# A change to a kernel

A Trainium2 kernel in raw Bass. Each change is traced through the code before it is run; then its result is given, and at the end why.

## The inputs

From the reference program:

~~~python
D_MODEL = 1024
BATCH = 1
SEQ = 256
DEPTH = 1
DILATED_PATTERNS = ((128, 1), (512, 4), (2048, 16))
N_GROUPS = len(DILATED_PATTERNS)
HEADS_PER_GROUP = 4
N_HEADS_A = N_GROUPS * HEADS_PER_GROUP
HEAD_DIM = 128
QKV_WIDTH = N_HEADS_A * HEAD_DIM
ATTN_OUT = HEADS_PER_GROUP * HEAD_DIM
CONV_DIM = D_MODEL
CONV_WIDTH = 31
D_FF = 2816
FFN_CONV_WIDTH = 3
N_BUCKETS = 32
MAX_DISTANCE = 2048
IN_WIDTH = 3 * QKV_WIDTH + 2 * CONV_DIM + 2 * D_MODEL
RMS_EPS = 1e-6
LN_EPS = 1e-5
NEG_INF = -1e30
CHUNK = 64
Q_BLOCK = 128
D_A = D_MODEL // 2
N_A = 64
H_A = D_A // N_A
LORA_W = max(32, int(round(1.8 * D_A ** 0.5 / 32)) * 32)
LORA_A = max(32, int(round(1.8 * D_A ** 0.5 / 32)) * 32)
LORA_G = max(32, int(round(0.6 * D_A ** 0.8 / 32)) * 32)
LNX_EPS = 64e-5
D_B = D_MODEL // 2
HD_B = 64
H_B = D_B // HD_B
D_FF_2 = ((8 * D_MODEL // 3 + 255) // 256) * 256
SHIFT_COLS = 3 * D_A + LORA_W + LORA_A + LORA_G
FOX_COLS = 3 * D_B + H_B
_drawn_inputs = setup_inputs
def setup_inputs(seed=0):
    out = dict(first_inputs(seed))
    for name, value in second_inputs(seed + 1).items():
        if name != "x":
            out[name + "_2"] = value
    return out
def setup_inputs(seed=0):
    import zlib
    import numpy as np
    out = dict(_drawn_inputs(seed))
    spreads = {}
    factors = {'b_gate': 7.942,
     'conv_ln_b': 3.286,
     'ffn_conv_b': 3.199,
     'ffn1_norm_2': 4.361,
     'mix_norm_2': 3.067,
     'rwkv_w_up_2': 8.0,
     'rwkv_a0_2': 8.0,
     'rwkv_k_k_2': 53.776,
     'rwkv_k_a_2': 6.026,
     'rwkv_lnx_g_2': 33.593,
     'rwkv_lnx_b_2': 64.0,
     'fox_f_bias_2': 2.793,
     'fox_q_norm_2': 8.0,
     'fox_k_norm_2': 8.0,
     'ffn2_norm_2': 4.808}
    for name, (base, spread) in spreads.items():
        noise = np.random.default_rng([zlib.crc32(name.encode()), seed]).standard_normal(out[name].shape)
        drawn = base * np.exp(spread * noise) if base else spread * noise
        out[name] = __import__('jax').numpy.asarray(drawn.astype(out[name].dtype))
    for name, factor in factors.items():
        out[name] = (out[name] * factor).astype(out[name].dtype)
    return out
~~~

## The kernel

This version passes the check below. Parts that the changes do not touch are left out, as marked.

~~~python
import math
from contextlib import ExitStack
import numpy as np
import concourse.bass as bass
from concourse import mybir
F32 = mybir.dt.float32
F32R = mybir.dt.float32r
ALU = mybir.AluOpType
ACT = mybir.ActivationFunctionType
AX = mybir.AxisListType
P = 128
T = 256
TT = T // P
D = 1024
NT = D // P
# ... lines 16 to 39 left out
RING = 3
CW = 2048
# ... lines 42 to 61 left out
        self.count = {}
    def value(self, name):
        return self.count.get(name, 0)
    def one(self, name):
        self.count[name] = self.count.get(name, 0) + 1
        return 1
def block_pair(nc, inp, out, scratch, shifted):
    ctx = ExitStack()
    with ctx:
        S = Signals(nc, ctx)
        def sb(name, shape, dt=F32):
            return ctx.enter_context(nc.sbuf_tensor(name, shape, dt))
        bank = [ctx.enter_context(nc.psum_tensor(f"bank{b}", [P, 512], F32)) for b in range(8)]
        raw = [sb(f"w_raw{s}", [P, CW]) for s in range(RING)]
        w_hi = [sb(f"w_hi{s}", [P, CW], F32R) for s in range(RING)]
# ... lines 77 to 87 stand in the diff
        def region(at, *shape):
            n = int(np.prod(shape))
            assert at + n <= ARENA
            v = arena[:, at:at + n]
            if len(shape) == 2:
                v = v.rearrange("p (a b) -> p a b", a=shape[0])
            if len(shape) == 3:
                v = v.rearrange("p (a b c) -> p a b c", a=shape[0], b=shape[1])
            return v
        def flat(v):
            return v.rearrange("p a b -> p (a b)")
        def pairs(b):
            return bank[b][:, :].rearrange("p (m t) -> p m t", m=2)
        def over(v, n):
            return v[:, None, :].to_broadcast([P, n, v.shape[1]])
        rows, staged = {}, []
        def stage(name, group, row, ap, lo=0):
            rows[name] = group * P + row
            staged.append((group, row, lo, ap))
        at = 0
# ... lines 108 to 114 left out
        at = 0
# ... lines 116 to 128 left out
        at = 2 * P
# ... lines 130 to 138 left out
        def col(name, t=0, lo=0, hi=P):
            return par[lo:hi, rows[name] + t:rows[name] + t + 1]
# ... lines 141 to 170 left out
        A_WO = len(chunks)
        for r in range(4):
            add((row_chunk(inp["w_out"], r), 0))
        A_END = len(chunks)
# ... lines 175 to 201 left out
        ffn_at = {}
# ... lines 203 to 205 left out
        B0 = len(chunks)
# ... lines 207 to 223 left out
        for r in range(4):
            add((row_chunk(inp["w_out_2"], r), 0))
        ffn_at[2] = feed_forward(lambda i: gate_source(2, i), lambda i: val_source(2, i),
# ... lines 227 to 233 stand in the diff
            landed.append(used[n % RING])
        q_t, k_t = region(0, GROUPS * HPG, T), region(3072, GROUPS * HPG, T)
# ... lines 236 to 243 left out
        gate_c = sq[:, :, :].rearrange("p q (m t) -> p (q m) t", m=2)
        mixed_a = region(3072, NT, T)
# ... lines 246 to 260 stand in the diff
        r_s, k_s, v_s = region(6144, HT, T), region(7168, HT, T), region(8192, HT, T)
# ... lines 262 to 267 left out
        early = region(17414, HT, T)
# ... lines 269 to 277 left out
        late, late_sq = region(4096, HT, T), region(5120, HT, T)
# ... lines 279 to 287 left out
        for n in [*range(A_PA), *range(B0, B_RP)]:
# ... lines 289 to 294 stand in the diff
        LEVELS = 5
        FUNITS = HT * TT
# ... lines 297 to 341 left out
        def ar_part(k):
# ... lines 343 to 350 stand in the diff
                else:
                    by_columns(n, n % RING, bank_of[n], fresh=fresh, midway=midway)
# ... lines 353 to 369 left out
            def turn_factors(src, b):
                for t in range(HT):
                    for tt in range(TT):
# ... lines 373 to 380 stand in the diff
            for t in range(HT):
# ... lines 382 to 585 left out
            for n in range(B_FP, ffn_at[2]):
                if n < B_WO:
                    r = n - B_FP
                    pe.wait_ge(S["f_out_lo"], FUNITS)
                    by_rows(n, n % RING, 4, Y_hi, Y_lo, HT + 2 * r, r == 0, r == 1)
# ... lines 591 to 598 stand in the diff
                    done = name
                    a.activation(flat(dst[:, 8 * f:8 * f + 8, :]), bank[b + f][:, :], ACT.Copy).then_inc(
# ... lines 601 to 760 left out
            v.tensor_scalar(nabs, z, -1.0, None, ALU.mult).then_inc(S["dve_step"], told.one("dve_step"))
# ... lines 762 to 796 left out
            v.tensor_scalar(z, z, 0.0, None, ALU.min).then_inc(S["dve_step"], told.one("dve_step"))
            dve.wait_ge(S["dve_step"], told.value("dve_step"))
            v.tensor_tensor(nabs, nabs, z, ALU.subtract).then_inc(S["dve_step"], told.one("dve_step"))
# ... lines 800 to 806 left out
                v.tensor_tensor(o, o, bank[4 + f][:, :], ALU.mult).then_inc(S["dve_step"], told.one("dve_step"))
# ... lines 808 to 813 left out
            v.tensor_tensor(flat(k_s), flat(k_s), flat(early), ALU.mult).then_inc(S["dve_step"], told.one("dve_step"))
            dve.wait_ge(S["dve_step"], told.value("dve_step"))
            v.tensor_tensor(flat(rate), flat(rate), flat(kk), ALU.mult).then_inc(S["dve_step"], told.one("dve_step"))
# ... lines 817 to 892 left out
                    v.tensor_tensor(state_t, state_t, src, ALU.add).then_inc(S["dve_step"], told.one("dve_step"))
# ... lines 894 to 992 left out
                        v.tensor_tensor(o, o, pairs(p), ALU.mult).then_inc(S["dve_step"], told.one("dve_step"))
# ... lines 994 to 999 left out
                    v.tensor_tensor(gb, gb, pairs(4 + p), ALU.mult).then_inc(S["dve_step"], told.one("dve_step"))
# ... lines 1001 to 1009 left out
        def _(sp):
            told = Count()
            def load(n, slot, parts):
# ... lines 1013 to 1016 left out
                elif n >= RING:
                    sp.wait_ge(S["w_lo"], n - (BY_POOL + 2))
                for src, c0 in parts:
# ... lines 1020 to 1026 stand in the diff
            for group, row, lo, ap in staged:
                if group > 0:
# ... lines 1029 to 1036 stand in the diff
                    sp.dma_start(out[0, t * P:(t + 1) * P, 512 * h:512 * (h + 1)],
                                 out_t[:, t, 512 * h:512 * (h + 1)]).then_inc(S["out_stored"], 16)
            sp.wait_ge(S["out_stored"], 16 * 2 * TT)
# ... lines 1040 to 1082 left out
            def split(n):
                pool.wait_ge(S["w_hi"], n + 1)
                g.tensor_tensor(w_lo[n % RING][:, :], raw[n % RING][:, :], w_hi[n % RING][:, :].bitcast(F32),
                                ALU.subtract).then_inc(S["w_lo_pool"], told.one("w_lo_pool"))
# ... lines 1087 to 1115 left out
        def _(act):
# ... lines 1117 to 1119 left out
            def split(n):
                if n >= TOTAL:
                    return
                slot = n % RING
                act.wait_ge(S[f"w_landed{slot}"], landed[n])
                if n > 2:
                    act.wait_ge(S["chunk_used"], n - 2)
                a.activation(w_hi[slot][:, :], raw[slot][:, :], ACT.Copy).then_inc(S["w_hi"], told.one("w_hi"))
            def square(p, source):
# ... lines 1129 to 1170 stand in the diff
                    n, c = ap.shape
# ... lines 1172 to 1178 stand in the diff
                def taps(side, i, done):
                    for m in range(2):
                        a.activation(acc[:, side, m, :], u_t[:, side, m * T:m * T + T], ACT.Identity,
                                     bias=tap_bias(side, i, m), scale=tap(side, i, m, 2)).then_inc(
# ... lines 1183 to 1290 left out
            for n in range(A_PA, A_END):
# ... lines 1292 to 1300 left out
                if n == A_WO - 1 or n == A_WO:
                    for p in (0, 1) if n < A_WO else (2, 3):
                        act.wait_ge(S["mixed"], p + 1)
                        a.activation(X_hi[:, 2 * p:2 * p + 2, :], mixed_a[:, 2 * p:2 * p + 2, :], ACT.Copy).then_inc(
                            S["mixed_hi"], told.one("mixed_hi"))
# ... lines 1306 to 1337 stand in the diff
                slot = n % RING
                dve.wait_ge(S["w_hi"], n + 1)
# ... lines 1340 to 1346 stand in the diff
                    v.reciprocal(rcol[:, 0:2], rcol[:, 2:4]).then_inc(S["rcol"], told.one("rcol"))
                    dve.wait_ge(S["rcol"], told.value("rcol"))
                    c = 0
                v.tensor_scalar(diag[:, 0, :], ident[:], rcol[:, c:c + 1], None, ALU.mult).then_inc(
                    S["dve_step"], told.one("dve_step"))
# ... lines 1352 to 1363 stand in the diff
                state["rstd"] += 1
                state["spread"] += 1
            def out_bank(n, dst, other=None):
                b = bank_of[n]
                dve.wait_ge(S["chunk_used"], n + 1)
# ... lines 1369 to 1412 stand in the diff
                def convolve(side, i, done, ready):
                    dve.wait_ge(S[ready], i * 2 + 2)
# ... lines 1415 to 1445 left out
                def low_part(i):
                    dve.wait_ge(S["f_ready"], told.value("f_ready"))
                    dve.wait_ge(S["f_hi"], before + i + 1)
                    y = slice(2 * (i % 2), 2 * (i % 2) + 2)
                    v.tensor_tensor(flat(Y_lo[:, y, :]), f_t, flat(Y_hi[:, y, :]).bitcast(F32),
                                    ALU.subtract).then_inc(S["f_lo"], told.one("f_lo"))
# ... lines 1452 to 1469 left out
                product(FPAIRS - 1)
# ... lines 1471 to 1489 stand in the diff
            dve.wait_ge(S["par_ready"], told.value("par_ready"))
# ... lines 1491 to 1594 left out
            for n in range(A_PA, A_END):
# ... lines 1596 to 1600 left out
                if n == A_AO + 1:
                    dve.wait_ge(S["gate_a"], NT)
                    dve.wait_ge(S["chunk_used"], A_PB)
                    for p in range(4):
                        v.tensor_tensor(mixed_a[:, 2 * p:2 * p + 2, :], gate_a[:, 2 * p:2 * p + 2, :],
                                        pairs(4 + p), ALU.mult).then_inc(S["attn_gated"], told.one("attn_gated"))
                    dve.wait_ge(S["gate_c"], NT)
                if n == A_WO - 1 or n == A_WO:
# ... lines 1609 to 1615 stand in the diff
                        v.tensor_tensor(gc, gc, pairs(p), ALU.mult).then_inc(S["dve_step"], told.one("dve_step"))
# ... lines 1617 to 1619 left out
                    for p in ps:
                        mp = mixed_a[:, 2 * p:2 * p + 2, :]
                        dve.wait_ge(S["mixed_hi"], p + 1)
                        v.tensor_tensor(X_lo[:, 2 * p:2 * p + 2, :], mp, X_hi[:, 2 * p:2 * p + 2, :].bitcast(F32),
# ... lines 1624 to 1651 stand in the diff
                elif isinstance(n, int) and n < BY_POOL:
                    pe.wait_ge(S["w_lo_pool"], n)
                else:
                    pe.wait_ge(S["w_lo"], n - (BY_POOL - 1))
            def three(o, w, x3, start=False, stop=False):
                (wh, wl), (xh, xl) = w, x3
# ... lines 1658 to 1667 stand in the diff
                        midway()
                    for m in range(2):
                        c = k * 256 + m * P
                        mm = three(bank[b][:, m * T:m * T + T], (w_hi[slot][:, c:c + P], w_lo[slot][:, c:c + P]),
                                   (hi[:, k, :], lo[:, k, :]), start=k == 0 and m == 0, stop=k == NT - 1)
                mm.then_inc(S["chunk_used"], told.one("chunk_used"))
                if fresh:
                    state["xg"] += 1
            def by_tokens(n, slot, b):
                split_ready(n)
                for k in range(NT):
                    wh, wl = (w[slot][:, k * 256:k * 256 + 256] for w in (w_hi, w_lo))
                    for t in range(TT):
                        xh, xl = (h[:, k, t * P:(t + 1) * P] for h in (X_hi, X_lo))
# ... lines 1682 to 1688 stand in the diff
                    steps = [(k, 2 * p + m) for p in range(4) for k in range(2) for m in range(2)]
                for at, (k, o) in enumerate(steps):
                    c = k * D + o * P
                    mm = three(bank[first_bank + o // 2][:, o % 2 * T:o % 2 * T + T],
                               (w_hi[slot][:, c:c + P], w_lo[slot][:, c:c + P]), (hi[:, k0 + k, :], lo[:, k0 + k, :]),
# ... lines 1694 to 1719 stand in the diff
                pe.wait_ge(S["diagonals"], state["diagonals"])
                for t in range(TT):
                    mm = pe.matmul(bank[3][:, t * P:t * P + P], ones[:, :], diag[:, t, :], start=True, stop=True)
                mm.then_inc(S["spread"], told.one("spread"))
# ... lines 1724 to 1731 stand in the diff
                        pe.wait_ge(S["gate_read"], i + before)
                    by_columns(at + 2, (b0 + 2) % RING, 2 * (1 - parity))
                    if first and i == 0:
                        pe.wait_ge(S["rstd"], state["rstd"])
                    else:
# ... lines 1737 to 1760 stand in the diff
            for n in range(A_GA):
                b = bank_of[n]
# ... lines 1763 to 1779 stand in the diff
                                       stop=True)
# ... lines 1781 to 1834 left out
            for n in range(A_PA, A_END):
# ... lines 1836 to 1846 left out
                elif n < A_WO:
                    r = n - A_PB
                    pe.wait_ge(S["silu_lo"], 2 + r + 1)
                    by_rows(n, n % RING, 0, X_hi, X_lo, 4 + 2 * r, False, r == 1, final=r == 1)
# ... lines 1851 to 1877 stand in the diff
    import concourse.bacc as _bacc
# ... lines 1879 to 1893 left out
~~~

## The check

Each version is built for the chip and then run in the instruction-level simulator with its race detector on. The run must end, and the outputs must be finite and agree with the reference within bounds. A version can fail by a data race, a semaphore race, a deadlock, NaN or inf, wrong values, a read of memory that it has not written, or a refusal by the build. The simulator fills memory that was never written with NaN and refuses most reads of bytes that still belong to an earlier tile. The race detector takes semaphore waits and drains, with what follows from them, as order. Queue order serves between TensorE's matmuls and transposes, except in the row-tile case below; on another engine it does not order a compute instruction's write after an earlier compute instruction's read, whatever the distance. It also counts as data races, when nothing orders them, two engines on one PSUM bank and 32-partition quadrant, reads included; two matmuls from different row tiles of one tiling mode into one bank and quadrant; and two Pool instructions in which different Q7 cores both read or both write the same 16 partitions, the cores being counted from each operand's start partition. A wait on an engine's compute instruction covers its earlier compute instructions. Most reads of SBUF or PSUM bytes last written under another tensor's name are refused, padding included.

## Change 1, to the kernel above

~~~diff
--- before.py
+++ after.py
@@ -77,11 +77,12 @@
         w_lo = [sb(f"w_lo{s}", [P, CW], F32R) for s in range(RING)]
         X_hi, X_lo = sb("X_hi", [P, NT, T], F32R), sb("X_lo", [P, NT, T], F32R)
         Y_hi, Y_lo = sb("Y_hi", [P, NT, T], F32R), sb("Y_lo", [P, NT, T], F32R)
-        x = sb("x", [P, NT, T])
+        x = sb("x", [P, TT, D])
         sq = sb("sq", [P, 4, 512])
         ident, ones, head_ones = sb("ident", [P, P]), sb("ones", [P, P]), sb("head_ones", [P, P])
         par = sb("par", [P, 5 * P])
         eps = sb("eps", [P, 4])
+        stat = sb("stat", [P, 18])
         rcol, rstd, diag = sb("rcol", [P, 4]), sb("rstd", [P, T]), sb("diag", [P, TT, P])
         ARENA = 18700
         arena = sb("arena", [P, ARENA])
@@ -227,7 +228,8 @@
                                  lambda i: down_source(2, i))
         TOTAL = len(chunks)
         BY_POOL = A_GA
-        LAYER_ENDS = (A_WO, A_END, ffn_at[1], B0, ffn_at[2], TOTAL)
+        HALF_FIRST = (B0, ffn_at[2])
+        TOKEN_ENDS = (A_END, ffn_at[1], B0, ffn_at[2], TOTAL)
         landed, used = [], [0] * RING
         for n, parts in enumerate(chunks):
             used[n % RING] += 16 * len(parts)
@@ -246,15 +248,14 @@
         onehot = region(13568, T)
         table = region(13568 + 256, GROUPS, 384)
         heads = region(13568 + 1408, 16)
-        x_in = region(0, TT, D)
         par_in = region(2048, 5, P)
         u_t = region(0, 2, 2 * T)
         acc = region(1024, 2, 2, T)
         act_t, f_t = region(2048, 2 * T), region(2560, 2 * T)
-        xg = region(4096, NT, T)
+        token_gain = region(8192, D)
         out_t = region(6144, TT, D)
         glu = region(3072, 2, 2, 2 * T)
-        gained = region(6144, 4, 2 * T)
+        gained = region(6144, TT, D)
         ar = region(0, NCH * HT, 2 * CHUNK)
         bonus, g_out = region(2048, HT, T), region(3072, HT, T)
         b_dec, k_dec = region(4096, HT, T), region(5120, HT, T)
@@ -289,6 +290,10 @@
             bank_of[n] = n % 3
             times[n % 3] += 1
             reads[n] = times[n % 3]
+        def turned_place(f, ends):
+            early, late = ((4, 5), (6, 7)) if ends in (0, ffn_at[2]) else ((2, 3), (4, 6 if ends == B0 else 5))
+            c = f % 4 // 2 * T
+            return bank[(early, late)[f // 4][f % 2]][:, c:c + T]
         def all_read(before):
             return [max([0] + [reads[n] for n in reads if n < before and bank_of[n] == b]) for b in range(3)]
         EXP_HALF = math.exp(-0.5)
@@ -343,8 +348,8 @@
             return ar.rearrange("p (c t) (k s) -> p t c k s", c=NCH, k=2)[:, :, :, k, :]
         def head(v, h, *rest):
             return v[(slice(HD * h, HD * (h + 1)), *rest)]
-        def pe_mixer(told, pe, state, by_columns, by_tokens, by_rows, sum_squares, spread):
-            def columns(n, fresh=False, tokens=False, midway=None):
+        def pe_mixer(told, pe, state, by_columns, by_tokens, by_rows, rows_to_tokens, turn_late_half, spread):
+            def columns(n, fresh=None, tokens=False, midway=None):
                 pe.wait_ge(S[f"bank{bank_of[n]}_read"], reads[n] - 1)
                 if tokens:
                     by_tokens(n, n % RING, bank_of[n])
@@ -373,8 +378,7 @@
                         mm = pe.transpose(bank[b + t // 2][:, t % 2 * T + tt * P:t % 2 * T + (tt + 1) * P],
                                           src[:, 2 * tt + t // 2, t % 2 * P:(t % 2 + 1) * P], ident[:])
                 mm.then_inc(S["factors_turned"], told.one("factors_turned"))
-            columns(B0, fresh=True)
-            sum_squares()
+            columns(B0, fresh=turn_late_half)
             columns(B0 + 1, midway=spread)
             pe.wait_ge(S["lora_landed"], 64)
             pe.wait_ge(S["lora_act"], 3)
@@ -591,8 +595,8 @@
                 else:
                     r = n - B_WO
                     pe.wait_ge(S["mixed_lo"], 4 + r + 1)
-                    by_rows(n, n % RING, 0, X_hi, X_lo, 2 * r, r == 0, r == 3, final=r == 3)
-        def act_mixer(told, act, a, split, square, root, spread, state):
+                    rows_to_tokens(n, n % RING, (X_hi, X_lo), 2 * r, r == 0, ffn_at[2] if r == 3 else None, base=0)
+        def act_mixer(told, act, a, split, spread, state):
             def copies(ready, count, dst, b, name):
                 act.wait_ge(S[ready], count)
                 for f in range(2):
@@ -1020,7 +1024,7 @@
                     k, c = src.shape[1], src.shape[2]
                     dst = raw[slot][:, :].rearrange("p (k c) -> p k c", k=k)[:, :, c0:c0 + c]
                     sp.dma_start(dst, src).then_inc(S[f"w_landed{slot}"], 16)
-            sp.dma_start(x_in, inp["x"].rearrange("a (t p) d -> p (a t) d", p=P)).then_inc(S["x_landed"], 16)
+            sp.dma_start(x[:, :, :], inp["x"].rearrange("a (t p) d -> p (a t) d", p=P)).then_inc(S["x_landed"], 16)
             for n in range(RING):
                 load(n, n % RING, chunks[n])
             sp.wait_ge(S["par_cleared"], 1)
@@ -1029,8 +1033,14 @@
                     n, c = ap.shape
                     sp.dma_start(par_in[row:row + n, group, lo:lo + c], ap).then_inc(S["rest_landed"], 16)
             sp.dma_start(heads[0:BUCKETS, 0:GROUPS * HPG], inp["rel_bias"]).then_inc(S["rel_landed"], 16)
+            gains = {A_WO: inp["norm_mix_post"][0, :], ffn_at[0] + 12: inp["norm_ffn_post"][0, :],
+                     ffn_at[2] + 12: inp["final_norm_2"]}
             for n in range(RING, TOTAL):
                 load(n, n % RING, chunks[n])
+                if n in gains:
+                    gain = gains[n]
+                    sp.dma_start(token_gain, bass.AP(gain.tensor, gain.offset, [[0, P], [1, D]])).then_inc(
+                        S["gain_landed"], 16)
             for t in range(TT):
                 for h in range(2):
                     sp.wait_ge(S["out_low" if h == 0 else "out_high"], t + 1)
@@ -1129,42 +1139,53 @@
                 if 4 * state["norm"] + p - 3 > 0:
                     act.wait_ge(S["sq_used"], 4 * state["norm"] + p - 3)
                 a.activation(sq[:, p, :], source, ACT.Square).then_inc(S["sq_ready"], told.one("sq_ready"))
-            def root(e):
+            def root_mean(t, halves, root, signal):
+                half, mean, whole = (stat[:, c + t:c + t + 1] for c in (0, 2, 4))
+                for h, (source, ready, count) in enumerate(halves):
+                    act.wait_ge(S[ready], count)
+                    a.activation(sq[:, h, :], source, ACT.Square, accum_out=half if h == 0 else whole).then_inc(
+                        S["half_squared"], told.one("half_squared"))
+                    act.wait_ge(S["half_squared"], told.value("half_squared"))
+                    if h == 0:
+                        a.activation(mean, half, ACT.Identity, bias=eps[:, 0:1], scale=1.0 / D).then_inc(
+                            S["act_step"], told.one("act_step"))
+                        act.wait_ge(S["act_step"], told.value("act_step"))
+                a.activation(root, whole, ACT.Sqrt, bias=mean, scale=1.0 / D).then_inc(S[signal], told.one(signal))
+            def tile_ready(last, t, h):
+                at = 2 * h + t if last in HALF_FIRST else 2 * t + h
+                if at == 3:
+                    return "chunk_used", last
+                return "tile_summed", 3 * TOKEN_ENDS.index(last) + at + 1
+            def token_root(t, ready):
+                root_mean(t, [(x[:, t, 512 * h:512 * (h + 1)], *ready(t, h)) for h in range(2)],
+                          rcol[:, 2 + t:3 + t], "column")
+            def root_table():
                 a.activation(small[:, 61:62], ones[:, 0:1], ACT.Sqrt)
-                act.wait_ge(S["sq_used"], 4 * state["norm"] + 4)
-                a.activation(rcol[:, 2:4], bank[3][:, 256:258], ACT.Sqrt, bias=eps[:, e:e + 1],
-                             scale=1.0 / D).then_inc(S["column"], told.one("column"))
-                act.wait_ge(S["column"], told.value("column"))
-                state["norm"] += 1
             def spread():
                 state["spread"] += 1
                 act.wait_ge(S["spread"], state["spread"])
                 a.activation(rstd[:], bank[3][:, 0:T], ACT.Copy).then_inc(S["rstd"], told.one("rstd"))
                 act.wait_ge(S["rstd"], told.value("rstd"))
-            def x_scaled(gain, ahead, first=False):
-                for p in range(4):
-                    act.wait_ge(S["x_updated"], 4 * state["upd"] + p + 1)
-                    for t in (2 * p, 2 * p + 1):
-                        a.activation(X_hi[:, t, :], x[:, t, :], ACT.Copy, scale=col(gain, t)).then_inc(
-                            S["xg_hi"], told.one("xg_hi"))
-                if first:
-                    split(1)
-                    act.wait_ge(S["constants"], 1)
-                for p in range(4):
-                    square(p, flat(x[:, 2 * p:2 * p + 2, :]))
+            def high_part(f, gain, ends):
+                act.wait_ge(S["x_turned"], state["upd"] * NT + f // 4 * 4 + 2 * (f % 2) + 2)
+                if f % 4 >= 2:
+                    act.wait_ge(S["xg_lo"], state["upd"] * NT + f - 2 + 1)
+                a.activation(X_hi[:, f, :], turned_place(f, ends), ACT.Copy, scale=col(gain, f)).then_inc(
+                    S["xg_hi"], told.one("xg_hi"))
+            def x_scaled(gain, ends, ahead):
+                for f in range(NT):
+                    high_part(f, gain, ends)
+                first = 4 * state["upd"] - 4
+                for t in range(TT):
+                    token_root(t, lambda t, h: ("x_updated", first + (2 * h + t if ends in HALF_FIRST else 2 * t + h) + 1))
                 state["upd"] += 1
-                root(0)
                 split(ahead)
                 spread()
             def post_norm(last):
-                for p in range(4):
-                    if p < 3:
-                        act.wait_ge(S["pair_summed"], 3 * LAYER_ENDS.index(last) + p + 1)
-                    else:
-                        act.wait_ge(S["chunk_used"], last)
-                    square(p, bank[4 + p][:, :])
-                root(0)
-                state["spread"] += 1
+                root_table()
+                for t in range(TT):
+                    root_mean(t, [(bank[4 + 2 * t + h][:, :], *tile_ready(last, t, h)) for h in range(2)],
+                              stat[:, 6 + t:7 + t], "post_root")
             act.wait_ge(S["par_cleared"], 1)
             for group, row, lo, ap in staged:
                 if group == 0:
@@ -1172,7 +1193,16 @@
                     act.dma_start(par_in[row:row + n, group, lo:lo + c], ap).then_inc(S["par_landed"], 16)
             split(0)
             act.wait_ge(S["par_ready"], 1)
-            x_scaled("norm_mix_pre", 2, first=True)
+            for f in range(NT):
+                high_part(f, "norm_mix_pre", 0)
+            state["upd"] += 1
+            split(1)
+            act.wait_ge(S["constants"], 1)
+            root_table()
+            for t in range(TT):
+                token_root(t, lambda t, h: ("x_landed", 16))
+            split(2)
+            spread()
             def feed(k):
                 b0, before = ffn_at[k], FPAIRS * state["ffn"]
                 state["ffn"] += 1
@@ -1306,32 +1336,31 @@
                 if A_WO - 1 <= n < A_END - 1:
                     split(n + 3)
             post_norm(A_END)
-            x_scaled("norm_ffn_pre", ffn_at[0] + 2)
+            x_scaled("norm_ffn_pre", A_END, ffn_at[0] + 2)
             feed(0)
             post_norm(ffn_at[1])
-            x_scaled("ffn1_norm_2", ffn_at[1] + 2)
+            x_scaled("ffn1_norm_2", ffn_at[1], ffn_at[1] + 2)
             feed(1)
-            x_scaled("mix_norm_2", B0 + 2)
-            act_mixer(told, act, a, split, square, root, spread, state)
-            x_scaled("ffn2_norm_2", ffn_at[2] + 2)
+            root_table()
+            x_scaled("mix_norm_2", B0, B0 + 2)
+            act_mixer(told, act, a, split, spread, state)
+            root_table()
+            x_scaled("ffn2_norm_2", ffn_at[2], ffn_at[2] + 2)
             feed(2)
-            for p in range(4):
-                act.wait_ge(S["x_updated"], 4 * state["upd"] + p + 1)
-                square(p, flat(x[:, 2 * p:2 * p + 2, :]))
-                for t in (2 * p, 2 * p + 1):
-                    a.activation(xg[:, t, :], x[:, t, :], ACT.Copy, scale=col("final_norm_2", t)).then_inc(
-                        S["xf_ready"], told.one("xf_ready"))
-            root(0)
-            act.wait_ge(S["rcol_final"], 1)
+            root_table()
             for t in range(TT):
-                act.wait_ge(S["high_back"], t + 1)
-                a.activation(out_t[:, t, 512:1024], bank[(2, 4)[t]][:, :], ACT.Copy, scale=rcol[:, t:t + 1]).then_inc(
-                    S["out_high"], told.one("out_high"))
+                root_mean(t, [(x[:, t, 512 * h:512 * (h + 1)], "x_updated", 16 + 2 * t + h + 1) for h in range(2)],
+                          stat[:, 6 + t:7 + t], "post_root")
+            for t in range(TT):
+                act.wait_ge(S["token_rstd"], t + 1)
+                act.wait_ge(S["y_gained"], 8 + 2 * t + 2)
+                o = out_t[:, t, 512:1024]
+                a.activation(o, o, ACT.Copy, scale=stat[:, 8 + t:9 + t]).then_inc(S["out_high"], told.one("out_high"))
         @block.vector
         def _(dve):
             told = Count()
             v = nc.vector
-            state = {"column": 0, "rstd": 0, "spread": 0, "xg": 0, "ffn": 0}
+            state = {"column": 0, "rstd": 0, "spread": 0, "xg": 0, "ffn": 0, "squared": 0}
             def split(n):
                 if n < BY_POOL or n >= TOTAL:
                     return
@@ -1340,7 +1369,7 @@
                 v.tensor_tensor(w_lo[slot][:, :], raw[slot][:, :], w_hi[slot][:, :].bitcast(F32),
                                 ALU.subtract).then_inc(S["w_lo"], told.one("w_lo"))
             def diagonals(invert=True):
-                state["column"] += 1
+                state["column"] += TT
                 dve.wait_ge(S["column"], state["column"])
                 c = 2
                 if invert:
@@ -1352,12 +1381,11 @@
                 v.tensor_scalar(diag[:, 1, :], ident[:], rcol[:, c + 1:c + 2], None, ALU.mult).then_inc(
                     S["diagonals"], told.one("diagonals"))
                 dve.wait_ge(S["diagonals"], told.value("diagonals"))
-            def x_low_pair(p, gain):
-                for t in (2 * p, 2 * p + 1):
-                    dve.wait_ge(S["xg_hi"], state["xg"] * NT + t + 1)
-                    v.scalar_tensor_tensor(out=X_lo[:, t, :], in0=x[:, t, :], scalar=col(gain, t),
-                                           in1=X_hi[:, t, :].bitcast(F32), op0=ALU.mult,
-                                           op1=ALU.subtract).then_inc(S["xg_lo"], told.one("xg_lo"))
+            def low_part(f, gain, ends):
+                dve.wait_ge(S["xg_hi"], state["xg"] * NT + f + 1)
+                v.scalar_tensor_tensor(out=X_lo[:, f, :], in0=turned_place(f, ends), scalar=col(gain, f),
+                                       in1=X_hi[:, f, :].bitcast(F32), op0=ALU.mult, op1=ALU.subtract).then_inc(
+                    S["xg_lo"], told.one("xg_lo"))
             def x_norm():
                 state["xg"] += 1
                 diagonals()
@@ -1369,44 +1397,51 @@
                 dve.wait_ge(S["rstd"], state["rstd"])
                 v.tensor_tensor(dst, pairs(b), over(rstd[:], 2), ALU.mult).then_inc(S[f"bank{b}_read"], 1)
                 dve.wait_ge(S[f"bank{b}_read"], reads[n])
-            def post_norm(gain, norms_before, next_gain):
-                for p in range(4):
-                    dve.wait_ge(S["sq_ready"], 4 * norms_before + p + 1)
-                    for m in range(2):
-                        v.tensor_scalar(gained[:, p, m * T:m * T + T], bank[4 + p][:, m * T:m * T + T],
-                                        col(gain, 2 * p + m), None, ALU.mult).then_inc(
-                            S["dve_step"], told.one("dve_step"))
-                diagonals()
-                state["spread"] += 1
-                dve.wait_ge(S["spread"], state["spread"])
-                for p in range(4):
-                    v.tensor_tensor(pairs(4 + p), gained[:, p, :].rearrange("p (m t) -> p m t", m=2),
-                                    over(bank[3][:, 0:T], 2), ALU.mult).then_inc(
+            def post_norm(last, next_gain):
+                e = TOKEN_ENDS.index(last)
+                dve.wait_ge(S["gain_landed"], 16 * (e + 1))
+                for t in range(TT):
+                    for h in range(2):
+                        c = slice(512 * h, 512 * (h + 1))
+                        dve.wait_ge(S["half_squared"], 4 * state["squared"] + 2 * t + h + 1)
+                        v.tensor_tensor(gained[:, t, c], bank[4 + 2 * t + h][:, :], token_gain[:, c], ALU.mult).then_inc(
+                            S["y_gained"], told.one("y_gained"))
+                    dve.wait_ge(S["post_root"], 2 * e + t + 1)
+                    v.reciprocal(stat[:, 8 + t:9 + t], stat[:, 6 + t:7 + t]).then_inc(
                         S["dve_step"], told.one("dve_step"))
                     dve.wait_ge(S["dve_step"], told.value("dve_step"))
-                    xp = flat(x[:, 2 * p:2 * p + 2, :])
-                    v.tensor_tensor(xp, xp, bank[4 + p][:, :], ALU.add).then_inc(
-                        S["x_updated"], told.one("x_updated"))
-                    dve.wait_ge(S["x_updated"], told.value("x_updated"))
-                    if p:
-                        x_low_pair(p - 1, next_gain)
-                x_low_pair(3, next_gain)
+                    dve.wait_ge(S["y_gained"], told.value("y_gained"))
+                    for h in range(2):
+                        c = slice(512 * h, 512 * (h + 1))
+                        v.scalar_tensor_tensor(out=x[:, t, c], in0=gained[:, t, c], scalar=stat[:, 8 + t:9 + t],
+                                               in1=x[:, t, c], op0=ALU.mult, op1=ALU.add).then_inc(
+                            S["x_updated"], told.one("x_updated"))
+                state["squared"] += 2
+                for f in range(NT):
+                    low_part(f, next_gain, last)
                 x_norm()
-            def residual(last, scale, next_gain=None, first_bank=4):
-                for p in range(4):
-                    if p < 3:
-                        dve.wait_ge(S["pair_summed"], 3 * LAYER_ENDS.index(last) + p + 1)
-                    else:
-                        dve.wait_ge(S["chunk_used"], last)
-                    xp = flat(x[:, 2 * p:2 * p + 2, :])
-                    v.scalar_tensor_tensor(out=xp, in0=bank[first_bank + p][:, :], scalar=scale, in1=xp,
-                                           op0=ALU.mult, op1=ALU.add).then_inc(S["x_updated"], told.one("x_updated"))
-                    dve.wait_ge(S["x_updated"], told.value("x_updated"))
-                    if p and next_gain:
-                        x_low_pair(p - 1, next_gain)
-                if next_gain:
-                    x_low_pair(3, next_gain)
-                    x_norm()
+            def residual_tile(last, scale, t, h, base=4):
+                at = 2 * h + t if last in HALF_FIRST else 2 * t + h
+                if at < 3:
+                    dve.wait_ge(S["tile_summed"], 3 * TOKEN_ENDS.index(last) + at + 1)
+                else:
+                    dve.wait_ge(S["chunk_used"], last)
+                o = x[:, t, 512 * h:512 * (h + 1)]
+                v.scalar_tensor_tensor(out=o, in0=bank[base + 2 * t + h][:, :], scalar=scale, in1=o, op0=ALU.mult,
+                                       op1=ALU.add).then_inc(S["x_updated"], told.one("x_updated"))
+            def residual(last, scale, next_gain, base=4):
+                residual_tile(last, scale, 0, 0, base)
+                residual_tile(last, scale, 1, 0, base)
+                low_part(0, next_gain, last)
+                low_part(1, next_gain, last)
+                residual_tile(last, scale, 0, 1, base)
+                low_part(2, next_gain, last)
+                low_part(3, next_gain, last)
+                residual_tile(last, scale, 1, 1, base)
+                for f in range(4, NT):
+                    low_part(f, next_gain, last)
+                state["squared"] += 1
+                x_norm()
             def feed(k):
                 b0, before = ffn_at[k], FPAIRS * state["ffn"]
                 state["ffn"] += 1
@@ -1471,19 +1506,15 @@
                 low_part(FPAIRS - 1)
                 split(b0 + 33)
                 split(b0 + 34)
-            for b in range(4):
-                dve.wait_ge(S["x_turned"], b + 1)
-                v.tensor_copy(flat(x[:, 2 * b:2 * b + 2, :]), bank[4 + b][:, :]).then_inc(
-                    S["x_updated"], told.one("x_updated"))
             dve.wait_ge(S["par_turned"], 1)
             v.tensor_copy(par[:, 0:P], bank[0][:, 0:P]).then_inc(S["par_ready"], told.one("par_ready"))
-            dve.wait_ge(S["x_updated"], told.value("x_updated"))
             dve.wait_ge(S["par_ready"], told.value("par_ready"))
             dve.wait_ge(S["w_hi"], 1)
             v.tensor_tensor(w_lo[0][:, :], raw[0][:, :], w_hi[0][:, :].bitcast(F32), ALU.subtract).then_inc(
                 S["w_lo_first"], told.one("w_lo_first"))
-            for p in range(4):
-                x_low_pair(p, "norm_mix_pre")
+            for f in range(NT):
+                low_part(f, "norm_mix_pre", 0)
+            state["squared"] += 1
             x_norm()
             dve.wait_ge(S["par_turned"], 2)
             v.tensor_copy(par[:, P:5 * P], bank[7][:, :]).then_inc(S["par_ready"], told.one("par_ready"))
@@ -1609,7 +1640,7 @@
                     ps = (0, 1) if n < A_WO else (2, 3)
                     for p in ps:
                         if p < 3:
-                            dve.wait_ge(S["pair_summed"], 3 * LAYER_ENDS.index(A_WO) + p + 1)
+                            dve.wait_ge(S["pair_summed"], p + 1)
                         else:
                             dve.wait_ge(S["chunk_used"], A_WO)
                         gc, mp = gate_c[:, 2 * p:2 * p + 2, :], mixed_a[:, 2 * p:2 * p + 2, :]
@@ -1624,28 +1655,34 @@
                                         ALU.subtract).then_inc(S["mixed_lo"], told.one("mixed_lo"))
                 if A_WO - 1 <= n < A_END - 1:
                     split(n + 3)
-            post_norm("norm_mix_post", 2, "norm_ffn_pre")
+            post_norm(A_END, "norm_ffn_pre")
             feed(0)
-            post_norm("norm_ffn_post", 4, "ffn1_norm_2")
+            post_norm(ffn_at[1], "ffn1_norm_2")
             feed(1)
             residual(B0, 0.5, "mix_norm_2")
             dve_mixer(told, dve, v, split, diagonals, out_bank, state)
-            residual(ffn_at[2], 1.0, "ffn2_norm_2", first_bank=0)
+            residual(ffn_at[2], 1.0, "ffn2_norm_2", base=0)
             feed(2)
-            residual(TOTAL, 0.5)
-            state["column"] += 1
-            dve.wait_ge(S["column"], state["column"])
-            v.reciprocal(rcol[:, 0:2], rcol[:, 2:4]).then_inc(S["rcol_final"], told.one("rcol_final"))
-            dve.wait_ge(S["rcol_final"], 1)
+            dve.wait_ge(S["gain_landed"], 48)
             for t in range(TT):
-                dve.wait_ge(S["low_back"], t + 1)
-                v.tensor_scalar(out_t[:, t, 0:512], bank[t][:, :], rcol[:, t:t + 1], None, ALU.mult).then_inc(
+                for h in range(2):
+                    residual_tile(TOTAL, 0.5, t, h)
+                    dve.wait_ge(S["x_updated"], told.value("x_updated"))
+                    c = slice(512 * h, 512 * (h + 1))
+                    v.tensor_tensor(out_t[:, t, c], x[:, t, c], token_gain[:, c], ALU.mult).then_inc(
+                        S["y_gained"], told.one("y_gained"))
+                dve.wait_ge(S["post_root"], 4 + t + 1)
+                v.reciprocal(stat[:, 8 + t:9 + t], stat[:, 6 + t:7 + t]).then_inc(
+                    S["token_rstd"], told.one("token_rstd"))
+                dve.wait_ge(S["token_rstd"], t + 1)
+                dve.wait_ge(S["y_gained"], 8 + 2 * t + 1)
+                o = out_t[:, t, 0:512]
+                v.tensor_scalar(o, o, stat[:, 8 + t:9 + t], None, ALU.mult).then_inc(
                     S["out_low"], told.one("out_low"))
         @block.tensor
         def _(pe):
             told = Count()
-            state = {"norm": 0, "xg": 0, "diagonals": 0, "rstd": 0, "ffn": 0}
-            AFTER_PAIRS, AFTER_RESIDUAL = (8, 12), (9, 13)
+            state = {"norm": 0, "xg": 0, "diagonals": 0, "rstd": 0, "ffn": 0, "ends": 0}
             def split_ready(n):
                 if isinstance(n, int) and n == 0:
                     pe.wait_ge(S["w_lo_first"], 1)
@@ -1658,10 +1695,12 @@
                 pe.matmul(o, wh, xh, start=start, stop=False, skip_group_check=True)
                 pe.matmul(o, wh, xl, start=False, stop=False, skip_group_check=True)
                 return pe.matmul(o, wl, xh, start=False, stop=stop, skip_group_check=True)
-            def by_columns(n, slot, b, source=None, fresh=False, midway=None):
+            def by_columns(n, slot, b, fresh=None, midway=None):
                 split_ready(n)
-                hi, lo = source or (X_hi, X_lo)
+                hi, lo = X_hi, X_lo
                 for k in range(NT):
+                    if fresh and k == 2:
+                        fresh()
                     if fresh:
                         pe.wait_ge(S["xg_lo"], state["xg"] * NT + k + 1)
                     if midway and k == 3:
@@ -1682,7 +1721,7 @@
                         mm = three(bank[b][:, t * T:t * T + T], (xh, xl), (wh, wl), start=k == 0 and t == 0,
                                    stop=k == NT - 1)
                 mm.then_inc(S["chunk_used"], told.one("chunk_used"))
-            def by_rows(n, slot, first_bank, hi, lo, k0, first, last, final=False, sums=()):
+            def by_rows(n, slot, first_bank, hi, lo, k0, first, last, final=False):
                 split_ready(n)
                 steps = [(k, o) for k in range(2) for o in range(NT)]
                 if final:
@@ -1694,26 +1733,57 @@
                                start=first and k == 0 and o % 2 == 0, stop=last and k == 1)
                     if final and at in (3, 7, 11):
                         mm.then_inc(S["pair_summed"], 1)
-                    if sums and at in sums:
-                        sum_pair(sums.index(at))
                 mm.then_inc(S["chunk_used"], told.one("chunk_used"))
-                if sums == AFTER_PAIRS:
-                    sum_pair(2)
-                    sum_pair(3)
-            def sum_pair(p):
-                if p == 0 and state["rstd"] > 0:
-                    pe.wait_ge(S["rstd"], state["rstd"])
-                pe.wait_ge(S["sq_ready"], 4 * state["norm"] + p + 1)
-                for m in range(2):
+            def turn(f, t, ends):
+                return pe.transpose(turned_place(f, ends)[:, t * P:(t + 1) * P], x[:, t, f * P:(f + 1) * P], ident[:])
+            def by_bank(h):
+                return [4 * h + f for f in (0, 2, 1, 3)]
+            def turn_half(h, ends):
+                for f in by_bank(h):
                     for t in range(TT):
-                        mm = pe.matmul(bank[3][:, 256 + t:257 + t], sq[:, p, m * T + t * P:m * T + t * P + P],
-                                       ones[:, 0:1], start=p == 0 and m == 0 and t == 0,
-                                       stop=p == 3 and m == 1, skip_group_check=True)
-                mm.then_inc(S["sq_used"], told.one("sq_used"))
-                state["norm"] += p == 3
-            def sum_squares():
-                for p in range(4):
-                    sum_pair(p)
+                        mm = turn(f, t, ends)
+                    mm.then_inc(S["x_turned"], told.one("x_turned"))
+            def turn_early_half(ends):
+                pe.wait_ge(S["x_updated"], 4 * TOKEN_ENDS.index(ends) + 2)
+                turn_half(0, ends)
+            def turn_late_half():
+                if state["ends"] in HALF_FIRST:
+                    pe.wait_ge(S["x_updated"], 4 * TOKEN_ENDS.index(state["ends"]) + 4)
+                    turn_half(1, state["ends"])
+            def turn_by_tokens(ends):
+                before = 4 * TOKEN_ENDS.index(ends)
+                for h in range(2):
+                    pe.wait_ge(S["x_updated"], before + h + 1)
+                    for f in by_bank(h):
+                        turn(f, 0, ends)
+                for h in range(2):
+                    pe.wait_ge(S["x_updated"], before + 2 + h + 1)
+                    for f in by_bank(h):
+                        turn(f, 1, ends).then_inc(S["x_turned"], told.one("x_turned"))
+            def rows_to_tokens(n, slot, both, k0, first, ends=None, base=4):
+                split_ready(n)
+                hi, lo = both
+                tiles = [(t, h) for t in range(TT) for h in range(2)]
+                if ends in HALF_FIRST:
+                    tiles = [(t, h) for h in range(2) for t in range(TT)]
+                steps = [(k, t, h) for k in range(2) for t, h in tiles] if ends is None else [
+                    (k, t, h) for t, h in tiles for k in range(2)]
+                for at, (k, t, h) in enumerate(steps):
+                    o = bank[base + 2 * t + h][:, :]
+                    c = k * D + 512 * h
+                    yh, yl = (y[:, k0 + k, t * P:(t + 1) * P] for y in (hi, lo))
+                    wh, wl = (w[slot][:, c:c + 512] for w in (w_hi, w_lo))
+                    last = ends is not None and k == 1
+                    pe.matmul(o, yh, wh, start=first and k == 0, stop=False, skip_group_check=True)
+                    pe.matmul(o, yl, wh, start=False, stop=False, skip_group_check=True)
+                    mm = pe.matmul(o, yh, wl, start=False, stop=last, skip_group_check=True)
+                    if last and at < 7:
+                        mm.then_inc(S["tile_summed"], told.one("tile_summed"))
+                    if ends in HALF_FIRST and at == 5:
+                        turn_early_half(ends)
+                mm.then_inc(S["chunk_used"], told.one("chunk_used"))
+                if ends is not None:
+                    state["ends"] = ends
             def spread(copied=True):
                 state["diagonals"] += 1
                 state["rstd"] += copied
@@ -1724,8 +1794,7 @@
             def feed(k):
                 b0, before = ffn_at[k], FPAIRS * state["ffn"]
                 state["ffn"] += 1
-                by_columns(b0, b0 % RING, 0, fresh=True)
-                sum_squares()
+                by_columns(b0, b0 % RING, 0, fresh=turn_late_half)
                 by_columns(b0 + 1, (b0 + 1) % RING, 1, midway=spread)
                 def body(i, at, parity, first=False):
                     if not first or i == 1:
@@ -1737,24 +1806,18 @@
                         pe.wait_ge(S["val_read"], i + before)
                     by_columns(at + 3, b0 % RING, 2 * (1 - parity) + 1)
                     pe.wait_ge(S["f_lo"], i + (before + 1))
-                    by_rows(at + 4, (b0 + 1) % RING, 4, Y_hi, Y_lo, 2 * parity, first and i == 0, False)
+                    rows_to_tokens(at + 4, (b0 + 1) % RING, (Y_hi, Y_lo), 2 * parity, first and i == 0)
                 body(0, b0, 0, first=True)
                 body(1, b0 + 3, 1, first=True)
                 with pe.Fori(1, (FPAIRS - 1) // 2) as h:
                     for parity in range(2):
                         body(h * 2 + parity, h * 6 + (b0 + 3 * parity), parity)
                 pe.wait_ge(S["f_lo"], before + FPAIRS)
-                by_rows(b0 + 32, (b0 + 32) % RING, 4, Y_hi, Y_lo, 0, False, True, final=True, sums=(AFTER_PAIRS, (), AFTER_RESIDUAL)[k])
-            def post_norm():
-                spread(False)
+                rows_to_tokens(b0 + 32, (b0 + 32) % RING, (Y_hi, Y_lo), 0, False, ends=(ffn_at[1], B0, TOTAL)[k])
             pe.wait_ge(S["ident_ready"], 1)
             pe.wait_ge(S["x_landed"], 16)
-            for b in range(4):
-                for m in range(2):
-                    for t in range(TT):
-                        mm = pe.transpose(bank[4 + b][:, m * T + t * P:m * T + t * P + P],
-                                          x_in[:, t, (2 * b + m) * P:(2 * b + m + 1) * P], ident[:])
-                mm.then_inc(S["x_turned"], told.one("x_turned"))
+            for h in range(2):
+                turn_half(h, 0)
             pe.wait_ge(S["par_landed"], 16 * sum(group == 0 for group, _, _, _ in staged))
             pe.transpose(bank[0][:, 0:P], par_in[:, 0, :], ident[:]).then_inc(S["par_turned"], told.one("par_turned"))
             pe.wait_ge(S["par_ready"], 1)
@@ -1763,17 +1826,16 @@
                 if reads[n] - 1 > 0:
                     pe.wait_ge(S[f"bank{b}_read"], reads[n] - 1)
                 if n < A_QKV + 12:
-                    by_columns(n, n % RING, b, fresh=n == 0, midway=spread if n == 1 else None)
+                    by_columns(n, n % RING, b, fresh=turn_late_half if n == 0 else None, midway=spread if n == 1 else None)
                 else:
                     by_tokens(n, n % RING, b)
                 if n == 0:
-                    sum_squares()
-                    pe.wait_ge(S["x_updated"], 4)
                     pe.wait_ge(S["rest_landed"], 16 * sum(group > 0 for group, _, _, _ in staged))
                     for group in range(1, 5):
                         mm = pe.transpose(bank[7][:, (group - 1) * P:group * P], par_in[:, group, :], ident[:])
                     mm.then_inc(S["par_turned"], told.one("par_turned"))
                     pe.wait_ge(S["rel_landed"], 16)
+                    pe.wait_ge(S["constants"], 1)
                     for g in range(GROUPS):
                         mm = pe.matmul(bank[6 - g // 2][0:HPG, g % 2 * T:g % 2 * T + T],
                                        heads[0:BUCKETS, g * HPG:g * HPG + HPG], onehot[0:BUCKETS, :], start=True,
@@ -1851,27 +1913,13 @@
                 else:
                     r = n - A_WO
                     pe.wait_ge(S["mixed_lo"], r + 1)
-                    by_rows(n, n % RING, 4, X_hi, X_lo, 2 * r, r == 0, r == 3, final=r == 3,
-                            sums=AFTER_PAIRS if r == 3 else ())
-            post_norm()
+                    rows_to_tokens(n, n % RING, (X_hi, X_lo), 2 * r, r == 0, A_END if r == 3 else None)
+            turn_by_tokens(A_END)
             feed(0)
-            post_norm()
+            turn_by_tokens(ffn_at[1])
             feed(1)
-            pe_mixer(told, pe, state, by_columns, by_tokens, by_rows, sum_squares, spread)
+            pe_mixer(told, pe, state, by_columns, by_tokens, by_rows, rows_to_tokens, turn_late_half, spread)
             feed(2)
-            def token_rows(t, h, tiles):
-                for f in tiles:
-                    mm = pe.transpose(bank[((0, 2), (1, 4))[t][h]][:, f * P:(f + 1) * P],
-                                      xg[:, 4 * h + f, t * P:(t + 1) * P], ident[:])
-                return mm
-            pe.wait_ge(S["xf_ready"], 4)
-            for t in range(TT):
-                token_rows(t, 0, range(4)).then_inc(S["low_back"], told.one("low_back"))
-            sum_pair(2)
-            sum_pair(3)
-            pe.wait_ge(S["xf_ready"], NT)
-            for t in range(TT):
-                token_rows(t, 1, range(4)).then_inc(S["high_back"], told.one("high_back"))
 _OUTS = [((1, 256, 1024), 'float32')]
 def kernel(**inputs):
     import numpy as _np
~~~

### Trace

**Step 1. Inventory, hunk by hunk.**
- `x` becomes token-major [P, TT, D]; `stat` [P, 18] is added.
- `HALF_FIRST` and `TOKEN_ENDS` replace `LAYER_ENDS`.
- `x_in` and `xg` go. `token_gain` takes arena 8192..9216; `gained` keeps 6144..8192.
- `turned_place` maps eight transposed tiles to PSUM banks: 4–7 for ends 0 and `ffn_at[2]`, otherwise 2, 3, 4 and 5 or 6.
- `columns(B0)` takes `turn_late_half` as `fresh`; the last mixer rows go to `rows_to_tokens` with base 0.
- SP loads `x` directly, and three gain rows on `gain_landed`.
- ACT: `root_mean`, `high_part`, `x_scaled`, `post_norm`, using `half_squared`, `act_step`, `column`, `post_root`.
- DVE: `low_part`, `post_norm`, `residual_tile`, the final scale.
- PE: `turn*`, `rows_to_tokens`, `tile_summed`; `sum_pair` and the old turn-back are removed.

**Step 2. First norm.** Is bank sharing between ACT and DVE ordered? `by_bank(0)` gives 0, 2, 1, 3. Tiles 0 and 2 lie in bank 4, tiles 1 and 3 in bank 5. `high_part(0)` waits `x_turned` 2, by which time both tiles of bank 4 are written. `high_part(1)` waits 4. `high_part(2)` waits `xg_lo` 1, so `low_part(0)` has left bank 4; `low_part(2)` waits `xg_hi` 3. Tiles 4–7 repeat this in banks 6 and 7. `by_columns(0)` writes bank 0 after `par_ready`. The parameter transposes into bank 7 follow `xg_lo` 8. Ordered by `act.wait_ge(S["xg_lo"], ...)`.

**Step 3. Counts.** `x_updated` gains 4 at each of five ends. At A_END `upd` is 1, so `first` is 0; at B0 it is 3 and `first` is 8. `half_squared` gives 4 at the start, then 5..8 for the first post norm, matching `squared` = 1; the second has `squared` = 3, hence 13..16. `post_root` runs 1, 2, then 3, 4, then 5, 6. `column` rises by two per norm, and `diagonals` adds `TT`. `y_gained` is 8 before the final part. `tile_summed` fires at `at` 1, 3, 5, and the fourth tile is `chunk_used`. All visible counts agree. Hidden convolution-norm counts cannot be checked.

**Step 4. Does `root_mean` compute the right number, without a self-race?** `mean` is half/D + eps and `root` is sqrt(whole/D + mean), which is the RMS. Each square waits its own `half_squared`, and `mean` waits `act_step`. Rewriting `stat` for the same t later follows DVE waits on `post_root` or `column`. Operands are legal: no DVE instruction here takes two PSUM tensors, the limit the Trainium skill's PSUM page sets. This closes.

**Step 5. A_END and `ffn_at[1]`.** Early tiles go to banks 2 and 3, late ones to 4 and 5. x_updated 1 follows `post_root` for t = 0 and both `y_gained` reads, so ACT and DVE have left banks 4 and 5, while t = 1 uses banks 6 and 7. The feed's `by_columns(b0, ..., 0)` writes bank 0 and then bank 1, outside the turned banks. Bank 3 is next written by `spread`, after all eight `xg_lo`. No conflict here.

**Step 6. `ffn_at[2]`.** Sums are in banks 0–3 and turned tiles in 4–7. `feed(2)` writes bank 0 after `xg_lo` shows that tile (0,0), bank 0, was consumed. Bank 1 is next written after all eight. Clean.

**Step 7. B0.** Sums are in 4–7; turned tiles are in early (2, 3), late (4, 6). Late tiles overwrite banks 4 and 6, whose sums (0,0) and (1,0) were consumed by x_updated +2. That half is safe. The next PE output bank differs from a feed's, though: `columns` passes `bank_of[n]`, and `bank_of[n] = n % 3`. Which bank is B0's?

Chunk counts: IN_WIDTH = 4608 + 2048 + 2048 = 8704, in chunks of 256 columns (CW 2048 = 8 × 256), so A_PA = 34. The convolution output has 1024 rows at 256 per chunk: two chunks in A_PA..A_AO and two in A_PB..A_WO (`r == 1` is last, k0 = `4 + 2 * r`). The attention output has 512 rows, so two chunks. `w_out` adds four. A_END = 44. Building lines 141–170 are partly left out; these numbers come from shapes and printed loops. A feed uses b0..b0+32, i.e. 33 chunks, so `ffn_at[1]` = 77 and B0 = 110.

110 % 3 = 2, so `columns(B0, fresh=turn_late_half)` accumulates into bank 2.

**Step 8. Following bank 2 at B0.** `turned_place(0, B0)` is bank 2 columns 0..255; `turned_place(2, B0)` is bank 2 columns 256..511. PE runs `turn_early_half(B0)` at `at == 5`, then finishes the last tile. `columns` waits `bank2_read`, which counts earlier chunk reads, not turned-tile reads. In `by_columns`, k = 0 waits only `xg_lo` ≥ 8·3 + 1 = 25, meaning `low_part(0)` is done. Then `three(bank[b][:, m * T:m * T + T], ...)` writes columns 0..255 and 256..511 of bank 2 for m = 0 and 1.

Meanwhile `high_part(2)` waits `x_turned` 26 (long met) and the same `xg_lo` 25, then ACT reads bank 2 columns 256..511. `low_part(2)` reads them on DVE later still. PE's first write and ACT's read are both released by the same increment, with nothing between them.

**Step 9. Could another wait order them?** `split_ready(B0)` concerns weights split in the preceding feed. `fresh()` at k == 2 waits `x_updated` 12, after k = 0 and 1 are issued. The k = 2 wait on `xg_lo` 27 would cover tile 2's reads, but two k steps of bank 2 writes precede it. Hence no edge. The PSUM page says a TensorE write against a ScalarE or VectorE read on one bank and quadrant collides. Even without a collision, tile 2 would be overwritten, so values would also be wrong.

**Step 10. Remaining places.** `token_gain`'s first DMA follows load(A_WO), whose wait covers a DVE split of A_WO−3. Earlier users of arena 8192..9216 in that phase are in left-out lines. Later gain loads follow DVE splits issued after the previous reads. In the final part, `out_t` halves are ordered by `y_gained` and `token_rstd`.

**Step 11. Weighing.** The first fault forecast is the unordered bank 2 access at B0: PE's first projection chunk against ACT's and DVE's reads of turned tile 2. It holds on every schedule if B0 % 3 is 2, which the shapes indicate. The overwritten tile would be the second symptom, met after the detector's report. The remaining doubt is in the hidden chunk list.

Verdict before the run: it fails with a data race (chance of passing: 17 in 100).

### Result

The version failed with a data race.

~~~text
PsumBankConflict: PSUM bank conflict (core 0): PE WRITE(bank2) and the earlier Activation READ(bank2) both use PSUM bank 2, partitions 0-31, and nothing orders them: the earlier instruction is Activation instruction #371 and engine PE is only synchronized with Activation instructions through #369.
Prior Instruction I-1500 : ACT Activation wait:S[xg_lo]>=25 out=[dt.float32r@X_hi_set+512:[[2048, 128], [1, 256]]] in=[dt.float32@bank2_set+256:[[512, 128], [1, 256]], 0, dt.float32@par_set+82:[[640, 128], [1, 1]], 0] func=ActivationFunctionType.Copy  update:S[xg_hi]++1
Current Instruction I-8015 :  PE Matmult wait:S[xg_lo]>=25 out=[dt.float32@bank2_set:[[512, 128], [1, 256]]] in=[dt.float32r@X_hi_set:[[2048, 128], [1, 256]], dt.float32r@w_hi2_set:[[2048, 128], [1, 128]]] start_tensor_calc=True stop_tensor_calc=False tile_size=(128, 128) tile_position=(0, 0) 
~~~

## Trying a fix

Steps 8 and 9 found this: xg_lo>=25 releases both Activation instruction #371, high_part(2) reading bank2+256, and the PE matmul of chunk B0 into bank2. The repair needs turned tiles outside B0's output bank; the consumed sum banks serve without another wait.

~~~diff
--- before.py
+++ after.py
@@ -292,5 +292,7 @@
             reads[n] = times[n % 3]
         def turned_place(f, ends):
-            early, late = ((4, 5), (6, 7)) if ends in (0, ffn_at[2]) else ((2, 3), (4, 6 if ends == B0 else 5))
+            early, late = ((4, 5), (6, 7)) if ends in (0, ffn_at[2]) else ((2, 3), (4, 5))
+            if ends == B0:
+                early, late = (4, 6), (5, 7)
             c = f % 4 // 2 * T
             return bank[(early, late)[f // 4][f % 2]][:, c:c + T]
~~~

At B0, x_updated 10 shows banks 4 and 6 consumed before the early turn; x_updated 12 does so for banks 5 and 7. The unfinished sum (1,1) stays in bank 7 until then. Chunk B0 writes bank 2 alone, and waits for all eight xg_lo before chunk B0+1 starts. Counts and space stay the same. The remaining risk is a later fault in the mixer, at ffn_at[2] or in the final scale, which this stop hid. Chance of passing: 72 in 100.

The patched version passed the check.

The run confirms that the order stands in the simulator; the patched version was not run on a chip. The patch cures the fault: at B0 the turned tiles use only banks 4 to 7, already emptied by `x_updated` 10 and 12, and chunk B0 writes bank 2. No wait is added and no printed overlap is given up. Bank 0 or 1 is next written after all eight `xg_lo` too, so neither would meet this fault with tiles 0 and 2; the earlier readers of these banks lie partly in left-out lines.

## Why change 1 failed

The deciding rule is the check's: two engines on one PSUM bank and quadrant need an order, reads included. Before the change the high and low parts of the projection input were taken from `x` in SBUF, so `bank2_read` had only chunk outputs to guard.

At the first two feeds `(2, 3)` is safe, because they write bank 0 and then bank 1.

A chip could be harmed: by the Trainium skill's PSUM page a TensorE write and a ScalarE read there at the same time collide, and k = 0 can also overwrite tile 2 before it is read.

The trace in hindsight. The forecast of the trace was right, and steps 7 to 9 decided it. Step 7 rested on shapes for the left-out chunk list; the printed `w_hi2` and `bank2` settle the remainder of 2. Step 3's hidden convolution-norm counts and step 10's earlier users of arena 8192..9216 rested on left-out lines; the patched version keeps those lines and passes, so the check raises nothing there. The overwritten tile of step 9 is the same fault's second effect; it was not seen in a run, and the patched version removes its cause. `low_part(2)` is a second unordered reader of bank 2 in the printed lines; the message names only the Activation read.

To carry over. When values are parked in PSUM banks for other engines to read, compute which bank the next matmul chunk takes at every call site, including rotations such as `n % 3`, and check that what orders its first write to that bank covers every reader of the bank, not only the reader of the first tile.
